# A change to a kernel

A Trainium2 kernel in raw Bass. Each change is traced through the code before it is run; then its result is given, and at the end why.

## The inputs

From the reference program:

~~~python
D_MODEL = 1024
BATCH = 1
SEQ = 512
DEPTH = 1
N_ATTN_HEADS = 8
HEAD_DIM = 64
ATTN_WIDTH = N_ATTN_HEADS * HEAD_DIM
N_CONV_GROUPS = 8
CONV_GROUP_DIM = 64
CONV_WIDTH = N_CONV_GROUPS * CONV_GROUP_DIM
CONV_KSIZE = 3
D_FF = 2816
Q_BLOCK = 128
N_SUBLAYERS = 3
N_MOD = 3
EPS = 1e-6
FFN_RES_WEIGHT = 0.5
MIX_IN_WIDTH = 3 * CONV_WIDTH + 3 * ATTN_WIDTH + 2 * D_MODEL
CHUNK = 64
PLE_DIM = 256
GMLP_GROUPS = 8
GMLP_GROUP_DIM = 128
GMLP_WIDTH = GMLP_GROUPS * GMLP_GROUP_DIM
GMLP_BLOCK = 128
FOX_HEADS = 16
FOX_HEAD_DIM = 64
FOX_WIDTH = FOX_HEADS * FOX_HEAD_DIM
CONV_WIDTH_2 = 3
N_BRANCH = 2
IN_COLS = 2 * GMLP_WIDTH + 3 * FOX_WIDTH + FOX_HEADS + N_BRANCH * D_MODEL
_drawn_inputs = setup_inputs
def setup_inputs(seed=0):
    out = dict(first_inputs(seed))
    for name, value in second_inputs(seed + 1).items():
        if name != "x":
            out[name + "_2"] = value
    return out
def setup_inputs(seed=0):
    import zlib
    import numpy as np
    out = dict(_drawn_inputs(seed))
    spreads = {}
    factors = {'norm1_g': 8.0,
     'norm2_g': 6.278,
     'b_merge': 8.0,
     'norm3_g': 45.82,
     'norm_mix_g_2': 4.313,
     'gmlp_ln_g_2': 8.0,
     'gmlp_ln_b_2': 8.0,
     'norm_ffn_g_2': 12.215,
     'conv_b_2': 12.459,
     'norm_ple_g_2': 200.0,
     'norm_final_g_2': 22.534,
     'gmlp_b_s_2': 3.014,
     'p_2': 8.0,
     'w_ple_2': 8.0,
     'w_ple_gate_2': 8.0}
    for name, (base, spread) in spreads.items():
        noise = np.random.default_rng([zlib.crc32(name.encode()), seed]).standard_normal(out[name].shape)
        drawn = base * np.exp(spread * noise) if base else spread * noise
        out[name] = __import__('jax').numpy.asarray(drawn.astype(out[name].dtype))
    for name, factor in factors.items():
        out[name] = (out[name] * factor).astype(out[name].dtype)
    return out
~~~

## The kernel

This version passes the check below. Parts that the changes do not touch are left out, as marked.

~~~python
import numpy as np
import concourse.bass as bass
import concourse.mybir as mybir
F32 = mybir.dt.float32
F32R = mybir.dt.float32r
BF16 = mybir.dt.bfloat16
OP = mybir.AluOpType
FN = mybir.ActivationFunctionType
D = 1024
S = 512
FF = 2816
KD = D // 128
NF = FF // 128
# ... lines 14 to 16 left out
PART_OF = [p for p, (_, n) in enumerate(PARTS) for _ in range(n)]
COLS = {}
NCOLS = 0
for _name, _n in [("c", 8), ("b_ada", 72), ("norm1_g", 8), ("norm2_g", 8), ("norm3_g", 8),
# ... lines 21 to 24 left out
    NCOLS += _n
SHIFT1, SCALE1, GATE1, SHIFT2, SCALE2, GATE2, SHIFT3, SCALE3, GATE3 = range(9)
MOD_ORDER = [SCALE1, SHIFT1, GATE1, SCALE2, SHIFT2, GATE2, SCALE3, SHIFT3, GATE3]
# ... lines 28 to 38 stand in the diff
def fox_fills():
    counts = []
    for p in range(1, 8):
# ... lines 42 to 45 left out
def ada_scaled(v):
    return v % 3 == 1 or v in (GATE1, GATE3)
# ... lines 48 to 51 left out
    def add(tag, ap, width=1024):
# ... lines 53 to 141 left out
    def inc(self, *event):
        self.raised += self.by
        assert self.value[event] == self.raised, (self.sem.name, event)
        return self.sem, self.by
class Signals:
    def __init__(self, nc):
        def new(name, events, by=1):
            return Signal(nc, name, list(events), by)
        tiles = range(KD)
# ... lines 151 to 157 left out
        self.ada_in = [new(f"ada_in{j}", [(i,) for i in range(j, len(PIECES), NADA)], 16)
                       for j in range(NADA)]
# ... lines 160 to 172 left out
        for n, item in enumerate(raw_fillers()):
            io[2 + n % 2].append(("raw out", *item))
        self.tmp_io = [new(f"tmp_io{j}", events, 16) for j, events in enumerate(io)]
# ... lines 176 to 181 left out
        self.zu_in = [new(f"zu_in{m}", [()], 16) for m in tiles]
        self.gate_in = [new(f"gate_in{j}", [("gb", m) for m in range(j, KD, 2)] +
                            [("ga", m) for m in range(j, KD, 2)], 16) for j in range(2)]
# ... lines 185 to 190 stand in the diff
                               ("ffn3",), ("end", 0), ("end", 1)])
        self.ple_mm = new("ple_mm", [(n,) for n in range(KD)])
# ... lines 193 to 200 left out
        self.gate_mm = new("gate_mm", [(half, m) for half in range(2) for m in tiles])
        self.c_silu = new("c_silu", [()])
# ... lines 203 to 209 stand in the diff
        self.a_hi = new("a_hi", [("ffn1", f) for f in range(NF)] + [("ep", 0, 0), ("ep", 0, 1)] +
                        [("ep", 1, 0), ("ep", 1, 1)] + [("ffn2", f) for f in range(NF)] +
# ... lines 212 to 238 left out
        self.sig = new("sig", [(half, m) for half in range(2) for m in tiles])
        self.const_v = new("const_v", [("idb",), ("mask1",), ("mask2",), ("ntri",), ("none",)])
# ... lines 241 to 255 stand in the diff
        self.resid = new("resid", [("ffn1", p, m) for p in range(3) for m in tiles] +
                         [("mix", m) for m in tiles] +
# ... lines 258 to 288 left out
        self.g_raw = new("g_raw", [(g, x) for g in tiles for x in ("bias", "gate")])
        self.g_lo = new("g_lo", [(g,) for g in tiles])
        self.ma = new("ma", [(m, x) for m in tiles for x in ("gate", "sum")])
        self.zp = new("zp", [("pad",)] + [(e, f) for f in range(NF) for e in ("gate", "up")])
        self.conv = new("conv", [(e, f, j) for f in range(NF) for e in ("gate", "up")
                                 for j in (1, 0)])
        self.e_raw = new("e_raw", [(half, m) for half in range(2) for m in tiles])
# ... lines 296 to 305 stand in the diff
        self.prob = new("prob", [(h, i) for h in range(16) for i in (3, 2, 1, 0)])
        self.zrstd = new("zrstd", [()])
# ... lines 308 to 311 left out
        self.engine = engine
        self.seen = {}
    def wait_ge(self, sem, value):
        if self.seen.get(sem.name, 0) < value:
            self.engine.wait_ge(sem, value)
            self.seen[sem.name] = value
# ... lines 318 to 321 left out
        self.at = 16512
        put = self.put
        self.UH, self.UL = put("UH", [128, KD, S], F32R), put("UL", [128, KD, S], F32R)
# ... lines 325 to 329 left out
        self.CA = put("CA", [128, KD], F32)
        self.ONE = put("ONE", [128, 8], F32)
        self.NEGHALF = put("NEGHALF", [128, 4], F32)
        self.VAR = put("VAR", [128, 16], F32)
        self.R = put("R", [128, 16], F32)
# ... lines 335 to 338 left out
        self.NTRIR = put("NTRIR", [128, 128], F32R)
        self.NONER = put("NONER", [128, 128], F32R)
# ... lines 341 to 346 left out
        at = self.at
# ... lines 348 to 350 left out
        self.TMP = put("TMP", [128, 4, S], F32)
# ... lines 352 to 354 left out
        self.H = put("H", [128, KD, S], F32)
# ... lines 356 to 365 left out
        at = self.at
# ... lines 367 to 372 left out
        put, self.at = self.put, self.arena
        self.AH1, self.AL1 = put("AH1", [128, 8, S], F32R), put("AL1", [128, 8, S], F32R)
        self.SIL1 = put("SIL1", [128, 2, S], F32)
        self.ADA = put("ADA", [128, NADA, D], F32)
# ... lines 377 to 380 left out
        put, self.at = self.put, self.h_at
# ... lines 382 to 401 left out
        put, self.at = self.put, self.arena
# ... lines 403 to 406 left out
        put, self.at = self.put, self.h_at
# ... lines 408 to 416 left out
        put, self.at = self.put, self.g_at
# ... lines 418 to 426 left out
        put, self.at = self.put, self.h_at
# ... lines 428 to 434 left out
class Weights:
# ... lines 436 to 440 left out
        self.at = {tag: c for c, (tag, _, _) in enumerate(self.order)}
# ... lines 442 to 467 left out
        mem, w = self.s.mem, self.order[c][2]
# ... lines 469 to 475 left out
    def load(self, last):
        s, on = self.s, self.s.on_sync
        while self.next_in <= min(last, self.n - 1):
            c = self.next_in
            self.next_in += 1
            _, ap, w = self.order[c]
# ... lines 482 to 484 left out
    def round(self, last):
        s, on = self.s, self.s.on_act
        while self.next_hi <= min(last, self.n - 1):
            c = self.next_hi
            self.next_hi += 1
            hi, _ = self.parts(c)
# ... lines 491 to 496 left out
        s, on = self.s, self.s.on_dve
# ... lines 498 to 509 left out
        s, on = self.s, self.s.on_pool
# ... lines 511 to 523 left out
    at = 0
# ... lines 525 to 534 left out
    tiles = range(KD)
# ... lines 536 to 539 left out
    at = 1
# ... lines 541 to 546 left out
    at = 0
# ... lines 548 to 552 left out
    at = 0
    take([0, 1], *[("fox " + kind, m) for kind, m in fox_fillers()])
    at = 2
# ... lines 556 to 564 left out
class Program(Signals):
    def __init__(self, nc, a, out):
# ... lines 567 to 570 left out
        self.on_pe, self.on_act, self.on_dve = Waiting(self.pe), Waiting(self.act), Waiting(self.dve)
        self.on_pool, self.on_sync = Waiting(self.pool), Waiting(self.sync)
        self.mem = Memory(nc)
        self.P = nc.alloc_psum_tensor("P", [128, 8, 512], F32)
        self.Z = self.P[:, 2:5, :].rearrange("p b c -> p (b c)")[:, 0:1280]
        self.W = Weights(self, a)
        self.bank = bank_plan()
        self.drained = {b: [] for b in range(8)}
# ... lines 579 to 581 left out
    def col(self, name, i=0):
        c = COLS[name][0] + i
        return self.mem.COLS[:, c:c + 1]
    def mod(self, v, m):
        return self.mem.MOD[:, v * KD + m:v * KD + m + 1]
    def mod_ready(self, v, m):
        return self.ada(PIECES.index((v, m)), "made" if ada_scaled(v) else "sum")
# ... lines 589 to 606 left out
def pe_bank(s, b):
    for e in s.drained[b]:
        s.on_pe.wait_ge(*e)
def pe_chunk(s, tag, hi, lo, n, ready, *drained):
    c, b, on = s.W.at[tag], s.bank[tag], s.on_pe
# ... lines 612 to 617 left out
        last = mm3(s.pe, s.P[:, b, :], (wh[:, cut], wl[:, cut]), (hi[:, i, :], lo[:, i, :]),
                   i == 0, i == n - 1)
    last.then_inc(*s.W.done.inc(c))
    s.drained[b] = list(drained)
def pe_group(s, tags, hi, lo, n, ready, drained, order=None):
    cs, on = [s.W.at[tag] for tag in tags], s.on_pe
    for a, i in order or [(a, i) for i in range(n) for a in range(len(tags))]:
# ... lines 625 to 631 left out
        last = mm3(s.pe, s.P[:, b, :], (wh[:, cut], wl[:, cut]), (hi[:, i, :], lo[:, i, :]),
                   i == 0, i == n - 1)
        if i == n - 1:
            last.then_inc(*s.W.done.inc(c))
            s.drained[b] = [drained(a)]
def pe_narrow(s, tag, m0, hi, lo, ready, which, drained):
    c, on = s.W.at[tag], s.on_pe
# ... lines 639 to 651 left out
    for m, b in enumerate(banks):
        s.drained[b] = [drained(m0 + m)]
def pe_tokens(s, kind, q, ready, drained):
    c, on, mem = s.W.at[(*kind, q)], s.on_pe, s.mem
    wh, wl = s.W.parts(c)
    on.wait_ge(*s.W.ready(c))
    for e in range(2):
        i = 2 * q + e
        on.wait_ge(*ready(i))
        for tb in range(4):
# ... lines 662 to 670 left out
            if i == KD - 1:
                s.drained[b] = [drained(tb)]
    last.then_inc(*s.W.done.inc(c))
def pe_sums(s, name, var, *accs):
    b = 5 if name == "start" else 7
    if s.small:
        s.on_pe.wait_ge(*s.small)
    for acc in accs:
        s.on_pe.wait_ge(*s.total(name, acc, KD - 1))
# ... lines 680 to 686 left out
def pe_row(s, r, name, drained, b=6):
    pe_bank(s, b)
    for tb in range(4):
        last = s.pe.matmul(s.P[:, b, tb * 128:(tb + 1) * 128],
                           r[:, tb:tb + 1].to_broadcast([128, 128]), s.mem.IDF[:, :],
                           start=tb == 0, stop=tb == 3, skip_group_check=True)
    last.then_inc(*s.row.inc(*name))
    s.drained[b] = [drained]
def pe_embedding(s, t, hi, lo):
# ... lines 696 to 698 left out
    s.on_pe.wait_ge(*s.W.ready(s.W.at["ple", q]))
    s.on_pe.wait_ge(*s.ep_lo(q, 1))
    pe_bank(s, b)
    for i in range(2):
        cut = slice((m * 2 + i) * 128, (m * 2 + i + 1) * 128)
        last = mm3(s.pe, s.P[:, b, :], (wh[:, cut], wl[:, cut]), (hi[:, 6 + i, :], lo[:, 6 + i, :]),
                   i == 0, i == 1)
    last.then_inc(*s.ple_mm.inc(t))
    s.drained[b] = [s.ple_raw(t)]
def pe_norm(s, name, q, hi, lo):
    mem = s.mem
    pe_embedding(s, 4 * q, hi, lo)
    pe_embedding(s, 4 * q + 1, hi, lo)
    pe_sums(s, name, s.var(name), 0)
    pe_embedding(s, 4 * q + 2, hi, lo)
# ... lines 714 to 719 stand in the diff
    on.wait_ge(*s.c_silu())
    on.wait_ge(*s.const_p("idf"))
    for m in range(KD):
        last = pe.matmul(s.P[:, 6 + m // 4, (m % 4) * 128:(m % 4 + 1) * 128],
                         mem.CA[:, m:m + 1].to_broadcast([128, 128]), mem.IDF[:, :],
# ... lines 725 to 733 stand in the diff
        todo = [(name, e, f) for f in range(f0, f0 + nf) for e in ("gate", "up")]
        if p == 0 and group:
            pe_group(s, todo[:group], mem.UH, mem.UL, KD, ready,
                     lambda a: done(*todo[a][1:]), order)
            todo = todo[group:]
        for n, tag in enumerate(todo):
            pe_chunk(s, tag, mem.UH, mem.UL, KD, ready, done(*tag[1:]))
            if name == "ffn3" and p == 0 and n == 0:
                pe_sums(s, "fox", s.var("fox"), 0)
            if name == "ffn3" and p == 0 and n == 1:
                s.on_pe.wait_ge(*s.rstd("fox"))
                pe_row(s, mem.R, ("fox",), s.rr("ffn3"))
        if back:
            pe_group(s, [(name, "down", p, m) for m in range(back)], hi, lo, nf,
                     lambda i: a_ready(f0 + i), lambda a: s.resid(name, p, a))
        for m in range(back, KD):
            pe_chunk(s, (name, "down", p, m), hi, lo, nf, lambda i: a_ready(f0 + i),
                     s.resid(name, p, m))
def first_order():
    at = {item: i for i, item in enumerate(ARRIVALS)}
# ... lines 754 to 760 stand in the diff
def pe_products(s, out, Q, K, KL, h, a, b, keys_first, start=True):
    p, e = (h // 2) % 2, h % 2
    for i, k in enumerate((K[e], KL[e])):
# ... lines 764 to 766 left out
        s.pe.matmul(out, x, y, start=start and i == 0, stop=False, skip_group_check=True)
def pe_values(s, V, name, h, hi, lo, free):
    pe, ob = s.pe, s.P[:, 7, :]
    for e in free:
        s.on_pe.wait_ge(*e)
    for j in range(4):
# ... lines 773 to 775 left out
        last = pe.matmul(ob[:, 128 * j:S], v, lo[:, of], start=False, stop=j == 3,
                         skip_group_check=True)
    last.then_inc(*s.value.inc(name, h))
def pe_mixer(s):
    pe, on, mem, Z = s.pe, s.on_pe, s.mem, s.Z
# ... lines 781 to 789 left out
    after = {"gb": lambda m: s.gb(m), "cx": lambda m: s.cx(m), "cc": lambda m: s.cv(m),
             "cb": lambda m: s.cb(m), "q": lambda m: s.qk_lo("a", 0, m),
             "k": lambda m: s.qk_lo("a", 1, m)}
    fillers = mixer_fillers()
    def fill(n=1):
        for _ in range(n):
# ... lines 796 to 801 left out
    for h in range(8):
# ... lines 803 to 812 left out
        on.wait_ge(*s.const_v("none"))
# ... lines 814 to 820 left out
        for j in range(4):
            of = slice(OFF[j], OFF[j] + WID[j])
            for part in (mem.SH, mem.SL):
                pe.matmul(Z[:, of], mem.NTRIR[:, :], part[:, of], start=False, stop=j == 3,
                          skip_group_check=True)
# ... lines 826 to 828 left out
        on.wait_ge(*s.soft_v(h, "sum lo"))
        for j in range(2):
            to = Z[:, OFF[j] + 128:OFF[j] + WID[j]]
            of = slice(OFF[j + 1] - 640, OFF[j + 1] - 640 + WID[j + 1])
            pe.matmul(to, mem.NONER[:, :], mem.RH[:, of], start=False, stop=False,
                      skip_group_check=True)
            last = pe.matmul(to, mem.NONER[:, :], mem.RL[:, of], start=False, stop=True,
                             skip_group_check=True)
# ... lines 837 to 843 left out
    for b in (2, 3, 4):
        s.drained[b] = [s.soft_a(7, "p")]
# ... lines 846 to 858 left out
def pe_fox(s):
    pe, on, mem, Z = s.pe, s.on_pe, s.mem, s.Z
    def ready(i):
        return s.u_lo("ffn2", i)
    def chunk(tag, *drained):
        pe_chunk(s, tag, mem.UH, mem.UL, KD, ready, *drained)
# ... lines 865 to 880 left out
        for _ in range(min(n, len(fillers))):
# ... lines 882 to 935 left out
        s.drained[b] = [s.zmax(15, 0), s.pt_lo(15, 2)]
    s.drained[5] = s.drained[6] = [s.pt_lo(15, 0)]
# ... lines 938 to 953 left out
        s.drained[b] = [s.g_raw(g, "bias")]
# ... lines 955 to 970 left out
def pe_last(s):
    pe, on, mem = s.pe, s.on_pe, s.mem
# ... lines 973 to 984 left out
        s.drained[b] = [s.e_raw(half, m)]
    def sums(half):
        j = end_slot(half, KD - 1)
        on.wait_ge(*s.small)
        for n, (src, e) in enumerate([(mem.SQ[:, half, :], s.total("end", half, KD - 2)),
                                      (mem.TMP[:, j, :], s.square("end", half, KD - 1))]):
            on.wait_ge(*e)
            for tb in range(2):
                last = pe.matmul(s.P[:, 7, tb:tb + 1], src[:, tb * 128:(tb + 1) * 128],
                                 mem.ONE[:, 0:1], start=n == 0 and tb == 0, stop=True,
                                 skip_group_check=True)
        last.then_inc(*s.sums.inc("end", half))
        s.small = s.var("end", half)
    def row(half):
# ... lines 999 to 1005 left out
        s.drained[6] = [s.o_row(half, KD - 1)]
# ... lines 1007 to 1057 left out
def act_square(s, name, m, src, free, acc=0, scale=1.0):
# ... lines 1059 to 1066 left out
    s.act.activation(dst, src, FN.Square, scale=scale).then_inc(*s.square.inc(name, acc, m))
def act_ple(s, t, free):
    s.on_act.wait_ge(*s.ple_mm(t))
    s.on_act.wait_ge(*free)
    s.act.activation(s.mem.TMP[:, t % 4, :], s.psum("ple", t), FN.Copy).then_inc(
        *s.ple_raw.inc(t))
def act_embedding(s, q, hi, PT, free):
    for i in range(2):
# ... lines 1075 to 1077 left out
        s.act.activation(hi[:, 6 + i, :], PT[:, i, :], FN.Copy).then_inc(*s.a_hi.inc("ep", q, i))
def act_norm(s, name, q, shift):
# ... lines 1080 to 1083 left out
    for i in range(KD):
        s.on_act.wait_ge(*s.scaled(name, i))
        s.on_act.wait_ge(*s.mod_ready(shift, i))
        s.on_act.wait_ge(*s.W.done(s.W.at[("ffn1", "up", NF - 1) if q == 0 else
                                          ("mix out", KD - 1)]))
        s.act.activation(s.mem.UH[:, i, :], s.mem.TMP[:, (i + 3) % 4, :], FN.Identity,
                         bias=s.mod(shift, i)).then_inc(*s.u_hi.inc(name, i))
def act_start(s):
    act, on, mem = s.act, s.on_act, s.mem
    c0 = COLS["c"][0]
    on.wait_ge(*s.cols_in())
    act.activation(mem.CA[:, :], mem.COLS[:, c0:c0 + KD], FN.Silu).then_inc(*s.c_silu.inc())
    for m in range(KD):
        on.wait_ge(*s.x_in[m // 2]())
        act_square(s, "start", m, mem.H[:, m, :], None)
    s.W.round(1)
    for m in range(KD):
        x = mem.TMP[:, m % 4, :]
# ... lines 1102 to 1111 stand in the diff
                   FN.Copy).then_inc(*s.c_all.inc())
    s.W.round(5)
def act_glu(s, name, e, f, hi, SIL, free):
    act, on = s.act, s.on_act
# ... lines 1116 to 1129 left out
    act.activation(hi[:, f - PARTS[p][0], :], SIL[:, f % 2, :], FN.Copy).then_inc(
        *s.a_hi.inc(name, f))
def act_first(s):
    mem, W = s.mem, s.W
# ... lines 1134 to 1158 left out
    act, on = s.act, s.on_act
# ... lines 1160 to 1164 left out
        last = act.activation(X[rows, p % 2, :], src[rows, :], FN.Copy, scale=scale)
# ... lines 1166 to 1168 left out
def act_head_out(s, e, h, hi, VT, free):
    act, on = s.act, s.on_act
# ... lines 1171 to 1173 left out
    act.activation(VT[rows, :], s.P[other, 7, :], FN.Copy).then_inc(*s.o_x.inc(e, h))
    on.wait_ge(*s.o_sum(e, h))
    act.activation(hi[rows, h // 2, :], VT[rows, :], FN.Copy).then_inc(*s.o_hi.inc(e, h))
def act_mixer(s):
    act, on, mem, W, Z = s.act, s.on_act, s.mem, s.W, s.Z
    act_norm(s, "ffn1", 0, SHIFT2)
    def v_evac(tb):
        src = s.psum("mix v", tb)
        hi, _ = value_parts(mem.V1, tb, 0)
# ... lines 1183 to 1185 left out
        act.activation(hi, by_head(src), FN.Copy).then_inc(*s.v_hi.inc("mix v", tb))
    def ga_evac(m):
# ... lines 1188 to 1190 left out
        act.activation(mem.GA[:, m, :], s.psum("mix ga", m), FN.Sigmoid,
                       bias=s.col("b_merge", m)).then_inc(*s.ga.inc(m))
# ... lines 1193 to 1196 left out
    def evac(kind, m):
        if kind in ("q", "k"):
            qk_evac(int(kind == "k"), m)
        elif kind == "gb":
# ... lines 1201 to 1207 left out
            act.activation(mem.TMP[:, 2 + m % 2, :], s.psum("mix gb", m), FN.Copy).then_inc(
                *s.gb.inc(m))
        elif kind == "cx":
# ... lines 1211 to 1213 left out
            act.activation(mem.CX[:, :], s.psum("mix cx", m), FN.Copy).then_inc(*s.cx.inc(m))
# ... lines 1215 to 1246 left out
        for _ in range(k):
# ... lines 1248 to 1251 left out
    for h in range(8):
        T = mem.T1
# ... lines 1254 to 1277 left out
        act.activation(x, x, FN.Sigmoid, bias=s.col("b_merge", 8 + m)).then_inc(*s.gbs.inc(m))
# ... lines 1279 to 1308 left out
    mem, W, on = s.mem, s.W, s.on_act
# ... lines 1310 to 1332 left out
    on, h = s.on_act, s.mem.H[:, m, :]
# ... lines 1334 to 1340 left out
def act_fox(s):
    act, on, mem, W = s.act, s.on_act, s.mem, s.W
    def v_evac(half, tb):
        src, r = s.psum("fox v", half, tb), mem.R[:, 4 + tb:5 + tb]
        hi, _ = value_parts(mem.V2, tb, half * 512)
# ... lines 1346 to 1349 left out
        act.activation(hi, by_head(src), FN.Copy, scale=r).then_inc(
            *s.v_hi.inc("fox v", half, tb))
# ... lines 1352 to 1383 left out
        for _ in range(min(k, len(fillers) - n)):
# ... lines 1385 to 1399 left out
        for j, bank, at, n in TURNED:
# ... lines 1401 to 1481 left out
def act_third(s):
    act, on, mem, W = s.act, s.on_act, s.mem, s.W
    def tap(e, f):
# ... lines 1485 to 1489 left out
        act.activation(mem.Y[:, n % 8, :], mem.ZP[:, n % 3, 2:S + 2], FN.Identity,
                       scale=s.col("conv_w_2", 4 * NF + i),
                       bias=s.col("conv_b_2", i)).then_inc(*s.tap.inc(e, f))
# ... lines 1493 to 1496 left out
    def upper(f):
# ... lines 1498 to 1501 left out
        act.activation(mem.AH3[:, f - PARTS[p][0], :], mem.Y[:, (2 * f + 1) % 8, :],
                       FN.Copy).then_inc(*s.a_hi.inc("ffn3", f))
    def out(m):
# ... lines 1505 to 1507 left out
        act.activation(mem.UH[:, m, :], x, FN.Copy, scale=s.col("norm_ple_g", m)).then_inc(
            *s.u_hi.inc("ffn3", m))
        act_square(s, "ffn3", m, x, s.sums("fox", 0))
    for p, (f0, nf) in enumerate(PARTS):
        for f in range(f0, f0 + nf + 1):
# ... lines 1513 to 1519 left out
            if f < f0 + nf:
                W.round(W.at["ffn3", "up", f] + 3)
                if f == 0:
                    on.wait_ge(*s.row("fox"))
                    on.wait_ge(*s.raw("zu", KD - 1))
                    act.activation(mem.RR[:, :], s.P[:, 6, :], FN.Copy).then_inc(
# ... lines 1526 to 1534 left out
def act_last(s):
    act, on, mem, W = s.act, s.on_act, s.mem, s.W
# ... lines 1537 to 1551 left out
    for n in range(18):
# ... lines 1553 to 1555 left out
        if n == 1:
            on.wait_ge(*s.row("ffn3"))
            on.wait_ge(*s.zp("up", NF - 1))
            act.activation(mem.RR[:, :], s.P[:, 6, :], FN.Copy).then_inc(*s.rr.inc("end"))
# ... lines 1560 to 1571 left out
def dve_total(s, name, m, acc=0):
    mem, on = s.mem, s.on_dve
    if m == 0:
        return
    slot, _ = square_slot(s, name, acc, m)
    on.wait_ge(*s.square(name, acc, m))
    if m > 1:
        on.wait_ge(*s.total(name, acc, m - 1))
    s.dve.tensor_tensor(mem.SQ[:, acc, :], mem.SQ[:, acc, :], mem.TMP[:, slot, :],
# ... lines 1581 to 1590 stand in the diff
            c = s.P[:, 6:8, :].rearrange("p a b -> p (a b)")
        else:
            on.wait_ge(*s.c_all())
            c = mem.CB[:, :]
        dve.tensor_tensor_reduce(piece, piece, c, 1.0, s.col("b_ada", v * KD + m), OP.mult,
                                 OP.add, mod).then_inc(*s.ada.inc(i, "sum"))
        if not ada_scaled(v):
            continue
        on.wait_ge(*s.ada(i, "sum"))
        if v % 3 == 1:
            g = s.col(("norm1_g", "norm2_g", "norm3_g")[v // 3], m)
            dve.tensor_scalar(mod, mod, 1.0, g, OP.add, OP.mult).then_inc(*s.ada.inc(i, "made"))
        else:
            dve.tensor_scalar(mod, mod, 0.5, None, OP.mult).then_inc(*s.ada.inc(i, "made"))
# ... lines 1605 to 1611 left out
def dve_start(s):
    dve, on, mem = s.dve, s.on_dve, s.mem
    s.next_ada = 0
    on.wait_ge(*s.const_p("idf"))
    dve.tensor_copy(mem.IDB[:, :], mem.IDF[:, :]).then_inc(*s.const_v.inc("idb"))
    on.wait_ge(*s.const_p("m1"))
    dve.tensor_copy(mem.MASK1[:, :], mem.TMP[:, 0, 0:128]).then_inc(*s.const_v.inc("mask1"))
    on.wait_ge(*s.const_p("m2"))
    dve.tensor_copy(mem.MASK2[:, :], mem.TMP[:, 2, 0:128]).then_inc(*s.const_v.inc("mask2"))
    dve.tensor_copy(mem.NTRIR[:, :], mem.NTRI).then_inc(*s.const_v.inc("ntri"))
    dve.tensor_copy(mem.NONER[:, :], mem.NONE).then_inc(*s.const_v.inc("none"))
    for m in range(1, KD):
# ... lines 1624 to 1644 stand in the diff
                      OP.mult).then_inc(*s.fgm.inc())
def dve_glu(s, name, e, f, hi, lo, SIL):
    dve, on = s.dve, s.on_dve
# ... lines 1648 to 1655 left out
    dve.tensor_tensor(lo[:, j, :], x, hi[:, j, :].bitcast(F32), OP.subtract).then_inc(
        *s.a_lo.inc(name, f))
def dve_down(s, name, p, m, gate, before):
# ... lines 1659 to 1661 left out
    s.on_dve.wait_ge(*s.mod_ready(gate, m))
# ... lines 1663 to 1665 left out
    mem, W = s.mem, s.W
# ... lines 1667 to 1694 left out
def dve_norm(s, name, q, scale, shift, before):
    dve, on, mem = s.dve, s.on_dve, s.mem
    dve_var(s, name, before)
    s.W.low(s.W.at["ple", q] + 3)
    def product(i):
# ... lines 1700 to 1704 left out
        else:
            on.wait_ge(*s.total(name, 0, 4))
        on.wait_ge(*(s.resid("ffn1", 2, i) if q == 0 else s.resid("mix", i)))
        on.wait_ge(*s.mod_ready(scale, i))
        dve.scalar_tensor_tensor(mem.TMP[:, (i + 3) % 4, :], mem.H[:, i, :], s.mod(scale, i),
                                 s.P[:, 6, :], OP.mult, OP.mult).then_inc(*s.scaled.inc(name, i))
    def lower(i):
        on.wait_ge(*s.scaled(name, i))
        on.wait_ge(*s.u_hi(name, i))
        on.wait_ge(*s.mod_ready(shift, i))
        dve.scalar_tensor_tensor(mem.UL[:, i, :], mem.TMP[:, (i + 3) % 4, :], s.mod(shift, i),
                                 mem.UH[:, i, :].bitcast(F32), OP.add, OP.subtract).then_inc(
# ... lines 1717 to 1735 left out
def dve_head_out(s, e, h, hi, lo, VT):
    dve, on = s.dve, s.on_dve
    rows, _ = head_rows(h)
    on.wait_ge(*s.o_x(e, h))
    dve.tensor_tensor(VT[rows, :], VT[rows, :], s.P[rows, 7, :], OP.add).then_inc(
# ... lines 1741 to 1743 left out
    dve.tensor_tensor(lo[rows, h // 2, :], VT[rows, :], hi[rows, h // 2, :].bitcast(F32),
                      OP.subtract).then_inc(*s.o_lo.inc(e, h))
def dve_mixer(s):
    dve, on, mem, W, Z = s.dve, s.on_dve, s.mem, s.W, s.Z
# ... lines 1748 to 1805 left out
        for _ in range(k):
# ... lines 1807 to 1810 left out
    for h in range(8):
        T = mem.T1
# ... lines 1813 to 1872 left out
    mem, W, on, dve = s.mem, s.W, s.on_dve, s.dve
# ... lines 1874 to 1904 left out
def dve_fox(s):
    dve, on, mem, W, Z = s.dve, s.on_dve, s.mem, s.W, s.Z
    V, R = mem.VAR, mem.R
# ... lines 1908 to 2005 left out
        for _ in range(min(k, len(fillers) - n)):
# ... lines 2007 to 2029 left out
        for j, bank, at, w in TURNED:
# ... lines 2031 to 2062 left out
    def normalise(tb):
        if tb == 0:
            on.wait_ge(*s.bn(1, 3))
            for i in range(4):
                last = dve.bn_aggr(MV[:, i, 0:2], ST[:, i, :])
            last.then_inc(*s.bn.inc("aggr"))
            on.wait_ge(*s.bn("aggr"))
            dve.tensor_scalar(MV[:, :, 2:3], MV[:, :, 1:2], EPS, None, OP.add).then_inc(
                *s.bn.inc("eps"))
        z = mem.ZV[:, tb, :]
        on.wait_ge(*s.zrstd())
        on.wait_ge(*s.lg_in())
        dve.scalar_tensor_tensor(z, z, MV[:, tb, 0:1], mem.LG, OP.subtract, OP.mult).then_inc(
            *s.zv_n.inc(tb, 0))
        on.wait_ge(*s.zv_n(tb, 0))
        on.wait_ge(*s.lb_in())
        dve.scalar_tensor_tensor(z, z, MV[:, tb, 3:4], mem.LB, OP.mult, OP.add).then_inc(
            *s.zv_n.inc(tb, 1))
# ... lines 2081 to 2087 left out
    def mixed(g):
        y = mem.TMP[:, g % 4, :]
        bias = mem.BS[:, g, :].unsqueeze(1).to_broadcast([128, 4, 128])
# ... lines 2091 to 2128 left out
        dve.tensor_tensor(x, x, mem.MB[:, m, :], OP.add).then_inc(*s.ma.inc(m, "sum"))
# ... lines 2130 to 2150 left out
    mem, on = s.mem, s.on_dve
# ... lines 2152 to 2157 left out
def dve_third(s):
    dve, on, mem, W = s.dve, s.on_dve, s.mem, s.W
    on.wait_ge(*W.done(W.at["fox out", KD - 1]))
    for i in range(3):
        last = dve.memset(mem.ZP[:, i, 0:2], 0.0)
# ... lines 2163 to 2183 left out
    def down(p, m):
# ... lines 2185 to 2187 left out
        if p == 0:
            on.wait_ge(*s.u_hi("fox", m))
# ... lines 2190 to 2212 left out
def dve_last(s):
    dve, on, mem, W = s.dve, s.on_dve, s.mem, s.W
    def total(half, m):
        if m in (0, KD - 1):
            return
        on.wait_ge(*s.square("end", half, m))
        if m > 1:
            on.wait_ge(*s.total("end", half, m - 1))
        dve.tensor_tensor(mem.SQ[:, half, 0:256], mem.SQ[:, half, 0:256],
                          mem.TMP[:, end_slot(half, m), 0:256], OP.add).then_inc(
                              *s.total.inc("end", half, m))
    def add(half, m):
# ... lines 2225 to 2230 left out
        on.wait_ge(*s.u_hi("ffn3", m))
# ... lines 2232 to 2244 left out
    def last(half, m0):
        hs = slice(256 * half, 256 * half + 256)
        for m in (m0, m0 + 1):
            on.wait_ge(*s.row("end", half))
            on.wait_ge(*s.x_end(half, m))
            dve.scalar_tensor_tensor(mem.Y[:, m, hs], mem.X[:, m, hs], s.col("norm_final_g", m),
                                     s.P[:, 6, 0:256], OP.mult, OP.mult).then_inc(
# ... lines 2252 to 2278 left out
def pool_power(s, out, in_, *name):
    s.pool.tensor_tensor(out, in_, s.mem.NEGHALF[:, 0:out.shape[1]], OP.pow).then_inc(
        *s.rstd.inc(*name))
def pool_start(s):
    pool, on, mem = s.pool, s.on_pool, s.mem
    for x, v in ((mem.ONE[:, :], 1.0), (mem.NEGHALF[:, :], -0.5), (mem.NONE, -1.0),
                 (mem.IDF[:, :], 1.0), (mem.TMP[:, 1, 0:128], 0.0)):
        pool.memset(x, v)
    pool.memset(mem.VAR[:, :], 1.0).then_inc(*s.const_p.inc("ones"))
    on.wait_ge(*s.const_p("ones"))
    for name, out, in_, op, fill, cols, cm in (
            ("idf", mem.IDF[:, :], mem.IDF[:, :], OP.is_equal, 0.0, 1, -1),
            ("ntri", mem.NTRI, mem.NONE, OP.is_ge, 0.0, -1, 1),
            ("m1", mem.TMP[:, 0, 0:128], mem.TMP[:, 1, 0:128], OP.is_gt, FAR, 1, -1),
            ("m2", mem.TMP[:, 2, 0:128], mem.TMP[:, 1, 0:128], OP.is_ge, FAR, -1, 1)):
# ... lines 2294 to 2307 stand in the diff
    for i in range(2):
        s.on_pool.wait_ge(*s.a_hi("ep", q, i))
        s.pool.tensor_tensor(lo[:, 6 + i, :], PT[:, i, :], hi[:, 6 + i, :].bitcast(F32),
                             OP.subtract).then_inc(*s.ep_lo.inc(q, i))
def pool_norm(s, name, before):
    s.on_pool.wait_ge(*s.var(name))
    s.on_pool.wait_ge(*s.row(before))
    pool_power(s, s.mem.R[:, 0:4], s.mem.VAR[:, 0:4], name)
# ... lines 2316 to 2319 left out
    pool, on, mem, W = s.pool, s.on_pool, s.mem, s.W
# ... lines 2321 to 2333 left out
def pool_fox(s):
    pool, on, mem, W = s.pool, s.on_pool, s.mem, s.W
# ... lines 2336 to 2357 left out
    pool.tensor_tensor(mem.MV[:, :, 3:4], mem.MV[:, :, 2:3], mem.NEGHALF[:, :].unsqueeze(2),
                       OP.pow).then_inc(*s.zrstd.inc())
    pool_norm(s, "fox", "ffn2")
def pool_third(s):
    pool, on, mem, W = s.pool, s.on_pool, s.mem, s.W
# ... lines 2363 to 2367 left out
    def lower(f):
# ... lines 2369 to 2371 left out
        pool.tensor_tensor(mem.AL3[:, j, :], mem.Y[:, (2 * f + 1) % 8, :],
                           mem.AH3[:, j, :].bitcast(F32), OP.subtract).then_inc(*s.a_lo_p.inc(f))
# ... lines 2374 to 2394 left out
def sync_modulation(s, last):
    while s.ada_at <= min(last, len(PIECES) - 1):
# ... lines 2397 to 2399 left out
        if i >= NADA:
            s.on_sync.wait_ge(*s.ada(i - NADA, "sum"))
        s.sync.dma_start(s.mem.ADA[:, i % NADA, :], s.a["w_ada"][v * KD + m]).then_inc(
# ... lines 2403 to 2407 left out
def sync_first(s):
    sync, on, mem, W = s.sync, s.on_sync, s.mem, s.W
    s.ada_at = 0
    sync.dma_start(mem.COLS[:, :], s.a["cols"]).then_inc(*s.cols_in.inc())
    for q in range(4):
        sync.dma_start(mem.H[:, 2 * q:2 * q + 2, :], s.a["x"][:, 2 * q:2 * q + 2, :]).then_inc(
# ... lines 2414 to 2450 left out
    sync, on, mem, W = s.sync, s.on_sync, s.mem, s.W
# ... lines 2452 to 2494 left out
def sync_fox(s):
    sync, on, mem, W = s.sync, s.on_sync, s.mem, s.W
# ... lines 2497 to 2522 left out
        for _ in range(min(k, len(fillers) - n)):
# ... lines 2524 to 2544 left out
    for m in range(KD):
        if m in (2, 4, 6):
            W.load(W.at["gmlp v", 0, m // 2] + 7)
        on.wait_ge(*s.tmp_io[2 + raws.index(("zu", m)) % 2]("raw out", "zu", m))
# ... lines 2549 to 2579 left out
def sync_last(s):
    sync, on, mem, W = s.sync, s.on_sync, s.mem, s.W
    W.load(W.n - 1)
    def fetch(n):
# ... lines 2584 to 2587 left out
        else:
            on.wait_ge(*W.done(W.at["fox out", KD - 1]))
            on.wait_ge(*s.ma(KD - 1, "sum"))
# ... lines 2591 to 2619 left out
def layout(v):
# ... lines 2621 to 2625 left out
    def packed_narrow(w, per):
        k, n = w.shape
        t = w.reshape(k // 128, 128, n // 128 // per, per, 128).transpose(2, 1, 3, 0, 4)
        return np.ascontiguousarray(t).reshape(n // 128 // per, 128, per * k)
    def packed_rows(w):
        k, n = w.shape
        t = w.reshape(k // 256, 2, 128, n // 512, 512).transpose(3, 0, 2, 1, 4)
        return np.ascontiguousarray(t).reshape(n // 512 * (k // 256), 128, 1024)
    def feature(x):
        return np.ascontiguousarray(x.T.reshape(x.shape[1] // 128, 128, x.shape[0]).transpose(
            1, 0, 2))
    cols = np.zeros((128, NCOLS), np.float32)
    for name, (c, n) in COLS.items():
        if name == "b_f":
            cols[0:16, c] = v["b_f_2"][0]
            continue
# ... lines 2642 to 2647 stand in the diff
    w_mix = v["w_mix_in"][0]
    return {
# ... lines 2650 to 2656 stand in the diff
        "w_mix_v": packed_rows(w_mix[:, 2560:3072]),
        "w_mix": packed(np.concatenate([w_mix[:, :2560], w_mix[:, 3072:]], axis=1)),
        "w_conv_out": packed_narrow(v["w_conv_out"][0], 2),
# ... lines 2660 to 2665 left out
        "w_in": packed(np.concatenate([w_in[:, 0:1024], w_in[:, 2048:4096], w_in[:, 5136:]],
# ... lines 2667 to 2690 left out
~~~

## The check

Each version is built for the chip and then run in the instruction-level simulator with its race detector on. The run must end, and the outputs must be finite and agree with the reference within bounds. A version can fail by a data race, a semaphore race, a deadlock, NaN or inf, wrong values, a read of memory that it has not written, or a refusal by the build. The simulator fills memory that was never written with NaN and refuses most reads of bytes that still belong to an earlier tile.

## Change 1, to the kernel above

~~~diff
--- before.py
+++ after.py
@@ -28,11 +28,14 @@
 PIECES = [(v, m) for m in range(KD) for v in (SCALE1, SHIFT1)] + \
     [(v, m) for v in MOD_ORDER[2:] for m in range(KD)]
 NADA = 6
+ON_PE = (1, 3)
+MADE = [0, 2, 1, 3] + list(range(4, len(PIECES)))
 ON_POOL = ("fox q", "fox k", "fox ga", "fox gb", "fox zu")
 HALF_ON_POOL = ("ple gate", "mix q", "mix k", "mix cx", "mix cc", "mix cb", "mix gb")
 OFF = [0, 640, 1024, 512]
 WID = [512, 384, 256, 128]
 TURNED = [(2, 4, 1024, 256), (1, 6, 512, 512), (0, 5, 0, 512)]
+WARM = 64
 HEAD_FILL = [4, 4, 4, 4, 4, 4, 3, 3]
 ARRIVALS = [("w", 0), ("m", 0), ("w", 1), ("w", 2), ("m", 1), ("w", 3), ("m", 2), ("w", 4),
             ("m", 3), ("m", 4), ("m", 5), ("m", 6), ("m", 7)]
@@ -185,6 +188,7 @@
         self.ple_in = [new(f"ple_in{j}", [(n,) for n in range(j, 16, 3)], 16) for j in range(3)]
         self.out_done = new("out_done", [(half, m) for half in range(2) for m in (0, 2, 4, 6)], 16)
         self.c_row = new("c_row", [()])
+        self.ada_mm = new("ada_mm", [(i,) for i in ON_PE])
         self.sums = new("sums", [("start", 0), ("ffn1", 0), ("mix", 0), ("ffn2", 0), ("ffn2", 1),
                                  ("fox", 0), ("ffn3", 0), ("end", 0), ("end", 1)])
         self.row = new("row", [("start",), ("ffn1",), ("mix",), ("fox1",), ("ffn2",), ("fox",),
@@ -203,7 +207,7 @@
         self.c_all = new("c_all", [()])
         self.square = new("square", squares + [("end", half, m) for half in range(2)
                                                for m in tiles])
-        self.u_raw = new("u_raw", [(m,) for m in tiles])
+        self.u_raw = new("u_raw", [(m,) for m in tiles[1:]])
         self.u_hi = new("u_hi", [(e, m) for e in ("start", "ffn1", "mix", "ffn2", "fox", "ffn3")
                                  for m in tiles])
         self.silu = new("silu", hidden)
@@ -241,15 +245,16 @@
         self.total = new("total", [e for e in squares if e[2]] +
                          [("end", half, m) for half in range(2) for m in range(1, KD - 1)])
         ada = []
-        for i, (v, m) in enumerate(PIECES):
+        for i in MADE:
             ada.append((i, "sum"))
-            if ada_scaled(v):
+            if ada_scaled(PIECES[i][0]):
                 ada.append((i, "made"))
         self.ada = new("ada", ada)
         self.var = new("var", [("start",), ("ffn1",), ("mix",), ("ffn2", 0), ("ffn2", 1),
                                ("ffn2", 2), ("ffn2", 3), ("ffn2", 4), ("ffn2", 5), ("fox",),
                                ("ffn3",), ("end", 0), ("end", 1)])
         self.normal = new("normal", [(m,) for m in tiles])
+        self.u_lo_first = new("u_lo_first", [()])
         self.fgm = new("fgm", [()])
         self.glu = new("glu", hidden)
         self.a_lo = new("a_lo", hidden)
@@ -296,10 +301,11 @@
         self.e_ple = new("e_ple", [(half, m) for half in range(2) for m in tiles])
         self.x_end = new("x_end", [(half, m) for half in range(2) for m in tiles])
         self.o_row = new("o_row", [(half, m) for half in range(2) for m in tiles])
-        self.const_p = new("const_p", [("ones",), ("idf",), ("ntri",), ("m1",), ("m2",)])
+        self.const_p = new("const_p", [("ones",), ("idf",), ("ntri",), ("m1",), ("m2",),
+                                       ("power",)])
         self.rstd = new("rstd", [("start",), ("ffn1",), ("mix",), ("ffn2", 0), ("ffn2", 1),
                                  ("fox",), ("ffn3",), ("end", 0), ("end", 1)])
-        self.u_lo_p = new("u_lo_p", [(m,) for m in tiles])
+        self.u_lo_p = new("u_lo_p", [(m,) for m in tiles[1:]])
         self.ep_lo = new("ep_lo", [(q, i) for q in range(2) for i in range(2)])
         self.merged = new("merged", [(m,) for m in tiles])
         self.kl_zero = new("kl_zero", [("a",), ("b",)])
@@ -714,6 +720,14 @@
     s.on_pe.wait_ge(*s.rstd(name))
     pe_row(s, mem.R, (name,), s.scaled(name, KD - 1))
     pe_embedding(s, 4 * q + 3, hi, lo)
+def pe_modulation(s, j):
+    i, mem = ON_PE[j], s.mem
+    s.on_pe.wait_ge(*s.ada_in[i % NADA](i))
+    for k in range(KD):
+        last = s.pe.matmul(s.P[:, 4 - j, 0:1], mem.ADA[:, i % NADA, k * 128:(k + 1) * 128],
+                           mem.CA[:, k:k + 1], start=k == 0, stop=k == KD - 1,
+                           skip_group_check=True)
+    last.then_inc(*s.ada_mm.inc(i))
 def pe_start(s):
     pe, on, mem = s.pe, s.on_pe, s.mem
     s.small = None
@@ -725,9 +739,17 @@
                          start=m % 4 == 0, stop=m % 4 == 3, skip_group_check=True)
     last.then_inc(*s.c_row.inc())
     s.drained[6] = [s.c_all(), s.ada(15, "sum")]
+    on.wait_ge(*s.const_v("none"))
+    for _ in range(WARM):
+        pe.matmul(s.P[:, 0, 0:128], mem.NTRIR[:, :], mem.NONER[:, :], start=True, stop=True,
+                  skip_group_check=True)
     pe_sums(s, "start", s.c_all(), 0)
+    pe_modulation(s, 0)
     on.wait_ge(*s.rstd("start"))
     pe_row(s, mem.R, ("start",), s.normal(KD - 1), 5)
+    pe_modulation(s, 1)
+    for j, i in enumerate(ON_PE):
+        s.drained[4 - j] = [s.ada(i, "sum")]
 def pe_ffn(s, name, hi, lo, ready, a_ready, done, group, back, order=None):
     mem = s.mem
     for p, (f0, nf) in enumerate(PARTS):
@@ -754,7 +776,7 @@
     return sorted([(c, m) for c in range(5) for m in range(KD)],
                   key=lambda x: (max(at["w", x[0]], at["m", x[1]]), x))
 def pe_first(s):
-    pe_ffn(s, "ffn1", s.mem.AH1, s.mem.AL1, lambda i: s.u_lo_p(i),
+    pe_ffn(s, "ffn1", s.mem.AH1, s.mem.AL1, lambda i: s.u_lo_p(i) if i else s.u_lo_first(),
            lambda f: s.a_lo("ffn1", f),
            lambda e, f: (s.silu if e == "gate" else s.glu)("ffn1", f), 5, 0, first_order())
     pe_norm(s, "ffn1", 0, s.mem.AH1, s.mem.AL1)
@@ -1102,10 +1124,14 @@
         on.wait_ge(*s.normal(m))
         on.wait_ge(*s.mod_ready(SCALE1, m))
         on.wait_ge(*s.mod_ready(SHIFT1, m))
-        act.activation(x, x, FN.Identity, scale=s.mod(SCALE1, m),
-                       bias=s.mod(SHIFT1, m)).then_inc(*s.u_raw.inc(m))
-        on.wait_ge(*s.u_raw(m))
-        act.activation(mem.UH[:, m, :], x, FN.Copy).then_inc(*s.u_hi.inc("start", m))
+        if m:
+            act.activation(x, x, FN.Identity, scale=s.mod(SCALE1, m),
+                           bias=s.mod(SHIFT1, m)).then_inc(*s.u_raw.inc(m))
+            on.wait_ge(*s.u_raw(m))
+            act.activation(mem.UH[:, m, :], x, FN.Copy).then_inc(*s.u_hi.inc("start", m))
+        else:
+            act.activation(mem.UH[:, m, :], x, FN.Identity,
+                           bias=s.mod(SHIFT1, m)).then_inc(*s.u_hi.inc("start", m))
         s.W.round(min(m + 2, 4))
     on.wait_ge(*s.c_row())
     act.activation(mem.CB[:, :].rearrange("p (a b) -> p a b", a=2), s.P[:, 6:8, :],
@@ -1581,10 +1607,17 @@
                         OP.add).then_inc(*s.total.inc(name, acc, m))
 def dve_modulation(s, n):
     dve, on, mem = s.dve, s.on_dve, s.mem
-    for i in range(s.next_ada, min(s.next_ada + n, len(PIECES))):
-        s.next_ada = i + 1
+    for at in range(s.next_ada, min(s.next_ada + n, len(PIECES))):
+        s.next_ada = at + 1
+        i = MADE[at]
         v, m = PIECES[i]
         piece, mod = mem.ADA[:, i % NADA, :], s.mod(v, m)
+        if i in ON_PE:
+            on.wait_ge(*s.ada_mm(i))
+            j = ON_PE.index(i)
+            dve.tensor_tensor(mod, s.P[:, 4 - j, 0:1], s.col("b_ada", v * KD + m),
+                              OP.add).then_inc(*s.ada.inc(i, "sum"))
+            continue
         on.wait_ge(*s.ada_in[i % NADA](i))
         if i < 2 * KD:
             on.wait_ge(*s.c_row())
@@ -1624,21 +1657,32 @@
         dve_total(s, "start", m)
     dve_modulation(s, 1)
     dve_var(s, "start", None)
-    dve_modulation(s, 1)
     s.W.low(0)
-    dve_modulation(s, 1)
+    dve_modulation(s, 2)
     def normalise(m):
         on.wait_ge(*s.row("start"))
         on.wait_ge(*s.x_in[m // 2]())
-        on.wait_ge(*(s.total("start", 0, (5, 6, 7, 4)[m]) if m < 4 else s.u_lo_p(m - 4)))
-        dve.tensor_tensor(mem.TMP[:, m % 4, :], mem.H[:, m, :], s.P[:, 5, :], OP.mult).then_inc(
-            *s.normal.inc(m))
+        on.wait_ge(*(s.total("start", 0, (5, 6, 7, 4)[m]) if m < 4 else
+                     s.u_lo_p(m - 4) if m > 4 else s.u_lo_first()))
+        if m:
+            dve.tensor_tensor(mem.TMP[:, m % 4, :], mem.H[:, m, :], s.P[:, 5, :],
+                              OP.mult).then_inc(*s.normal.inc(m))
+        else:
+            on.wait_ge(*s.mod_ready(SCALE1, m))
+            dve.scalar_tensor_tensor(mem.TMP[:, m, :], mem.H[:, m, :], s.mod(SCALE1, m),
+                                     s.P[:, 5, :], OP.mult, OP.mult).then_inc(*s.normal.inc(m))
     normalise(0)
-    for m in range(KD):
-        if m:
-            dve_modulation(s, min(2, 2 * KD - s.next_ada))
-        if m + 1 < KD:
-            normalise(m + 1)
+    normalise(1)
+    on.wait_ge(*s.normal(0))
+    on.wait_ge(*s.mod_ready(SHIFT1, 0))
+    on.wait_ge(*s.u_hi("start", 0))
+    dve.scalar_tensor_tensor(mem.UL[:, 0, :], mem.TMP[:, 0, :], s.mod(SHIFT1, 0),
+                             mem.UH[:, 0, :].bitcast(F32), OP.add, OP.subtract).then_inc(
+                                 *s.u_lo_first.inc())
+    dve_modulation(s, 1)
+    for m in range(2, KD):
+        normalise(m)
+        dve_modulation(s, 2)
     g, n = COLS["final_g"][0], COLS["norm_mix_g"][0]
     on.wait_ge(*s.cols_in())
     dve.tensor_tensor(mem.FGM[:, :], mem.COLS[:, g:g + KD], mem.COLS[:, n:n + KD],
@@ -2294,14 +2338,18 @@
         pool.affine_select(out=out, in_=in_, compare_op=op, fill=fill, base=0,
                            pattern=[[cols, 128]], channel_multiplier=cm).then_inc(
                                *s.const_p.inc(name))
+    pool.tensor_tensor(mem.R[:, 12:16], mem.VAR[:, 12:16], mem.NEGHALF[:, :], OP.pow).then_inc(
+        *s.const_p.inc("power"))
     on.wait_ge(*s.var("start"))
     pool_power(s, mem.R[:, 0:4], mem.VAR[:, 0:4], "start")
     s.W.low_pool(1)
     for m in range(KD):
-        on.wait_ge(*s.u_raw(m))
-        on.wait_ge(*s.u_hi("start", m))
-        pool.tensor_tensor(mem.UL[:, m, :], mem.TMP[:, m % 4, :], mem.UH[:, m, :].bitcast(F32),
-                           OP.subtract).then_inc(*s.u_lo_p.inc(m))
+        if m:
+            on.wait_ge(*s.u_raw(m))
+            on.wait_ge(*s.u_hi("start", m))
+            pool.tensor_tensor(mem.UL[:, m, :], mem.TMP[:, m % 4, :],
+                               mem.UH[:, m, :].bitcast(F32), OP.subtract).then_inc(
+                                   *s.u_lo_p.inc(m))
         s.W.low_pool(min(m + 2, 4))
     s.W.low_pool(5)
 def pool_embedding(s, q, hi, lo, PT):
@@ -2642,6 +2690,11 @@
         key = {"norm_mix_g": "norm_mix_g_2", "norm_ffn_g": "norm_ffn_g_2",
                "norm_ple_g": "norm_ple_g_2", "norm_final_g": "norm_final_g_2"}.get(name, name)
         cols[:, c:c + n] = np.asarray(v[key]).reshape(n, 128).T
+    w_ada = np.ascontiguousarray(v["w_ada"][0].T).reshape(9 * KD, 128, D)
+    for i in ON_PE:
+        r = PIECES[i][0] * KD + PIECES[i][1]
+        w_ada[r] = v["w_ada"][0][:, r * 128:(r + 1) * 128].reshape(KD, 128, 128).transpose(
+            1, 0, 2).reshape(128, D)
     w_in = v["w_in_2"][0]
     f = np.zeros((D, 128), np.float32)
     f[:, 0:16] = w_in[:, 5120:5136]
@@ -2650,7 +2703,7 @@
         "x": feature(v["x"][0]),
         "p": feature(v["p_2"][0, 0]),
         "cols": cols,
-        "w_ada": np.ascontiguousarray(v["w_ada"][0].T).reshape(9 * KD, 128, D),
+        "w_ada": w_ada,
         "w_ple": packed_narrow(v["w_ple_2"][0], 4),
         "w_gu1": packed(v["ffn1_w_gu"][0]),
         "w_down1": packed(v["ffn1_w_down"][0]),
~~~

### Trace

1. Hunks in the diff's order.
   - Constants: `ON_PE = (1, 3)`, `MADE`, `WARM = 64`.
   - Signals: new `ada_mm`, `u_lo_first`, and a `power` event last in `const_p`; `u_raw` and `u_lo_p` lose event 0; `ada` events follow `MADE`.
   - PE: `pe_modulation` writes P banks 4 and 3, column 0; 64 warm matmuls write bank 0; `drained[4]` and `drained[3]` are set; `pe_first` takes `u_lo_first` for tile 0.
   - ACT: tile 0 goes straight from TMP slot 0 to UH[0].
   - DVE: `dve_modulation` follows `MADE` and adds a bias to the product from PSUM for pieces 1 and 3; `dve_start` is reordered and makes UL[0].
   - Pool: a power on `R[:, 12:16]`; tile 0 is skipped.
   - Layout: two `w_ada` blocks are stored differently.

2. Which pieces are 1 and 3? PIECES starts (SCALE1,0), (SHIFT1,0), (SCALE1,1), (SHIFT1,1), so both are SHIFT1, v = 0. `ada_scaled(0)`: 0 % 3 is 0 and 0 is no gate, so only "sum" exists for them and the `continue` skips no "made". The values of `ada` are: (0,sum) 1, (0,made) 2, (2,sum) 3, (2,made) 4, (1,sum) 5, (3,sum) 6, (4,sum) 7. DVE increments through `MADE[at]` in that order, so the assert in `inc` holds.

3. Is the matrix product right? The layout gives ADA[p, k*128+j] = w[k*128+p, r*128+j], by `reshape(KD,128,128).transpose(1,0,2)`. The matmul takes that 128 by 128 block as the stationary operand and `CA[:, k:k+1]` as the moving one. It accumulates over k = 0..7 with start at 0 and stop at 7. CA[p,k] is silu of c[k*128+p], since `cols` is `reshape(n, 128).T`. The output row j is the modulation entry, and `b_ada` at column v*KD+m is added. The row r matches the DMA's `v * KD + m`. Correct.
   The in-place store needs a writable array. `np.ascontiguousarray` of a transposed numpy array copies, so it is writable; if `v` held immutable arrays it might not be. The start of `layout` is left out, so this rests open.

4. Operands of the new instructions. The PE output is one fp32 column in PSUM with fp32 SBUF operands, the form `pe_sums` also uses with `ONE[:, 0:1]`. The DVE add has one PSUM and one SBUF input; the Trainium skill's PSUM page allows at most one tensor input from PSUM. The new `scalar_tensor_tensor` for tile 0 has H in SBUF and bank 5 in PSUM. The UL[0] one has two SBUF inputs, TMP and UH, both starting at partition 0, so the different-quadrant hang condition is not met. The Pool power touches SBUF only. All legal.

5. Are PE's reads initialised? CA: `on.wait_ge(*s.c_silu())` stands earlier in `pe_start`. ADA slots 1 and 3: `s.ada_in[i % NADA](i)` is waited in full. NTRIR and NONER: `const_v("none")` is value 5, above "ntri" at 4. On DVE the two copies come after `const_p("m2")`, which is value 5 and covers NTRI. Pool makes these without waiting on PE. No cycle.

6. Bank 0 after the warm matmuls: nobody reads it, each matmul has start=True, and the next writer is PE again with start at `i == 0`. The skill's PSUM page says matmul writes land in issue order. Closed.

7. Banks 4 and 3: do DVE's reads collide with later PE writes? DVE reads bank 4 after `ada_mm(1)` (value 1) and bank 3 after `ada_mm(3)` (value 2). Between those reads PE writes bank 5 for the row, a different bank. The next matmul group finds `drained[4] = [ada(1)]` and `drained[3] = [ada(3)]`. The wait in `pe_group` falls in lines left out, though the list is what `pe_bank` waits on. Nothing printed resets these lists before the group.

8. ADA slot reuse: piece 7 goes into slot 1 after `s.ada(1, "sum")`, piece 9 into slot 3 after `ada(3)`. DVE raises these after `ada_mm`, hence after PE has read the slot. Piece 8 waits `ada(2)` = 3, already passed when 7 waited for 5. Ordered.

9. Deadlock walk.
   - DVE: piece 0, `dve_var`, `W.low(0)`, then pieces 2 and 1. Piece 1 needs `ada_mm(1)`, which PE issues after the start sums and before waiting for `rstd`. The sums need only squares and totals, already made.
   - Pool: the power, then `var("start")`, then rstd. PE: the row, then `pe_modulation(1)`, which waits on ADA slot 3 alone.
   - DVE: `normalise(0)`, `normalise(1)`, then `u_hi("start", 0)`. ACT makes that from `normal(0)`, `ada(0, made)` = 2 and `ada(1, sum)` = 5, all earlier on DVE. Then UL[0], then piece 3, whose `ada_mm(3)` needs only the row.
   - m = 2: normalise, pieces 4 and 5. m = 5 needs `u_lo_p(1)`, which needs pieces 2 and 3. m = 6 needs `u_lo_p(2)`, from 4 and 5. m = 7 needs `u_lo_p(3)`, from 6 and 7, made after m = 3. Last trip: pieces 14 and 15. Total 4 + 12 = 16.

10. `ada(1)` now comes after `W.low(0)`, where it came before. Could sync block at piece 7 before loading weight 0? ARRIVALS lists ("w", 0) first and m = 3, which holds pieces 6 and 7, after ("w", 4). The issuing lines of `sync_first` are left out. On that list weight 0 precedes the block. Piece 9 needs `ada(3)`, which needs ACT tile 0, itself after only `W.round(1)`. No cycle appears.

11. TMP slot 0. DVE writes it in `normalise(0)` after total (0,5). ACT reads it, raising `u_hi`; DVE reads it for UL[0], raising `u_lo_first`. `normalise(4)` waits `u_lo_first`, and that instruction had itself waited `u_hi`. Both readers are finished. Pool no longer reads tile 0.

12. Values of tile 0: TMP holds H*scale*rstd, UH = round(TMP + shift), UL = TMP + shift − UH. The old path gave scale*(H*rstd) + shift. These agree to rounding.

13. PE readiness: tile 0 waits `u_lo_first`, raised after `u_hi`, so both halves are covered. Tiles 1 to 7 go through Pool's `u_lo_p`, whose Pool instruction waited `u_hi`. Both Pool's and ACT's first event is now tile 1, matching the shortened lists. A left-out use of event 0 cannot be checked.

14. Pool power: VAR is memset to 1.0 whole and "ones" is waited; NEGHALF was set by an earlier memset on the same partitions. The result 1.0 goes to `R[:, 12:16]`, away from `R[:, 0:4]`. "power" is raised after m2, in list order. `dve_var` is left out; the start result lies in `VAR[:, 0:4]`, which Pool reads next, so columns 12 to 15 do not meet it.

15. Banks 6 and 7: ACT's copy to CB follows m = 7, which waited `ada(15, sum)`. All DVE reads of the c row are therefore over, and ACT and DVE do not share the bank.

16. No fault follows from the printed lines. The riskiest new access is DVE's read of banks 4 and 3, closed by `on.wait_ge(*s.ada_mm(i))` before it and `s.drained[4 - j] = [s.ada(i, "sum")]` after it. Residual risk lies in the left-out sync order, other users of event 0, and the writability of `w_ada`. The forecast is a pass.

Verdict before the run: it passes the check (chance of passing: 86 in 100).

### Result

The version passed the check. It also gave the right result on a Trainium2 chip.

## Why change 1 passed

A near version failed with a data race:

~~~text
PsumBankConflict: PSUM bank conflict (core 0): PE WRITE(P) and the earlier DVE READ(P) both use PSUM bank 4, partitions 0-31, and nothing orders them: the earlier instruction is DVE instruction #21 and engine PE is only synchronized with DVE instructions through #16.
Prior Instruction I-13256 : DVE TensorTensor wait:S[ada_mm]>=1 out=[dt.float32@MOD_55_set:[[72, 128], [1, 1]]] in=[dt.float32@P_set+2048:[[4096, 128], [1, 1]], dt.float32@COLS_54_set+8:[[349, 128], [1, 1]]] op=AluOpType.add  update:S[ada]++1
[cut]
~~~

From that version to this one:

~~~diff
--- before.py
+++ after.py
@@ -725,5 +725,5 @@
     s.on_pe.wait_ge(*s.ada_in[i % NADA](i))
     for k in range(KD):
-        last = s.pe.matmul(s.P[:, 4, j:j + 1], mem.ADA[:, i % NADA, k * 128:(k + 1) * 128],
+        last = s.pe.matmul(s.P[:, 4 - j, 0:1], mem.ADA[:, i % NADA, k * 128:(k + 1) * 128],
                            mem.CA[:, k:k + 1], start=k == 0, stop=k == KD - 1,
                            skip_group_check=True)
@@ -749,5 +749,6 @@
     pe_row(s, mem.R, ("start",), s.normal(KD - 1), 5)
     pe_modulation(s, 1)
-    s.drained[4] = [s.ada(ON_PE[-1], "sum")]
+    for j, i in enumerate(ON_PE):
+        s.drained[4 - j] = [s.ada(i, "sum")]
 def pe_ffn(s, name, hi, lo, ready, a_ready, done, group, back, order=None):
     mem = s.mem
@@ -1615,5 +1616,5 @@
             on.wait_ge(*s.ada_mm(i))
             j = ON_PE.index(i)
-            dve.tensor_tensor(mod, s.P[:, 4, j:j + 1], s.col("b_ada", v * KD + m),
+            dve.tensor_tensor(mod, s.P[:, 4 - j, 0:1], s.col("b_ada", v * KD + m),
                               OP.add).then_inc(*s.ada.inc(i, "sum"))
             continue
~~~

The easiest place to break is PE's second product. In `pe_start`, `pe_modulation(s, 0)` fills column 0 of bank 4, and DVE reads it after `on.wait_ge(*s.ada_mm(i))`. PE then waits for `rstd("start")`, writes the row into bank 5 and runs `pe_modulation(s, 1)`. That call waits only on `ada_in` for piece 3. DVE's add for piece 1 comes after `dve_var` and `s.W.low(0)`, so `rstd` says nothing about it.

The line that keeps this right is `s.P[:, 4 - j, 0:1]`: piece 3 goes to bank 3, so the unordered write and read never share a bank. The later PE users are held by `s.drained[4 - j] = [s.ada(i, "sum")]`.

The near version used `s.P[:, 4, j:j + 1]`, two columns of bank 4. Its message names the DVE add that waits `S[ada_mm]>=1`, reading `P_set+2048` (bank 4), with PE synchronized only through #16 while the add is #21. The message does not print the PE instruction, but it can only be piece 3's product: the later groups on bank 4 are held by `s.drained[4] = [s.ada(ON_PE[-1], "sum")]`, which DVE raises after this add. The deciding rule is the Trainium skill's PSUM page: two engines on one bank and quadrant at once collide even at disjoint columns. The race detector enforces it.

The trace in hindsight. The forecast was right. Step 7 decided it, with different banks for the two products, but it tested only the row in bank 5 and the next group against DVE's reads. It never set PE's piece 3 write beside DVE's piece 1 read, which nothing orders. Step 16 credits the wait on `ada_mm` and the `drained` lists; the near version had that wait and a list on piece 3, and still raced. Step 7's "Between those reads PE writes bank 5 for the row" is loose: nothing holds the row until DVE has read bank 4, and PE also writes piece 3's product before the second read. Steps 3, 7, 10, 13 and 14 lean on left-out lines; step 10 also guesses that each "m" arrival holds two pieces. The pass settles the writable `w_ada` and the absence of a cycle in this build.

To carry over. When one engine fills several small PSUM results in turn and another drains them, check each later write against the earlier result's read: without a wait between them the two need different banks or different quadrants, since disjoint columns do not separate them.
